# A change to a kernel

A Trainium2 kernel in raw Bass. Each change is traced through the code before it is run; then its result is given, and at the end why.

## The inputs

From the reference program:

~~~python
D_MODEL = 1024
BATCH = 1
SEQ = 256
DEPTH = 2
CHUNK = 64
N_META = 16
N_MIXERS = 2
EPS = 1e-6
GLA_HEADS = 4
GLA_KEY = D_MODEL // 2
GLA_DK = GLA_KEY // GLA_HEADS
GLA_DV = D_MODEL // GLA_HEADS
GLA_GATE_RANK = 16
GLA_TAU = 16.0
GLA_IN = 2 * GLA_KEY + 2 * D_MODEL
ATT_HEADS = 8
ATT_HEAD_DIM = D_MODEL // ATT_HEADS
KV_LATENT = 256
IDX_HEADS = 8
IDX_DIM = 64
TOPK_MAX = 256
Q_BLOCK = 128
DSA_IN = ATT_HEADS * ATT_HEAD_DIM + KV_LATENT + IDX_HEADS * IDX_DIM + IDX_DIM + IDX_HEADS
REL_BUCKETS = 32
REL_MAX_DIST = 128
D_FF = -(-(8 * D_MODEL) // (3 * 256)) * 256
N_GLA = (DEPTH + 1) // 2
N_DSA = DEPTH // 2
N_A = DEPTH // 2
N_B = DEPTH - N_A
LEFT_CHUNKS = 8
BAND = (LEFT_CHUNKS + 1) * CHUNK
PAD = LEFT_CHUNKS * CHUNK
D_RNN = D_MODEL
LRU_BLOCKS = 8
LRU_BW = D_RNN // LRU_BLOCKS
CONV_W = 4
LRU_C = 8.0
N_HEADS = 16
HEAD_DIM = D_MODEL // N_HEADS
MAX_REL = 2 * CHUNK
MIN_REL = -(CHUNK - 1)
NREL = MAX_REL - MIN_REL + 1
D_FF_2 = 4 * D_MODEL
def setup_inputs(seed=0):
    out = dict(first_inputs(seed))
    for name, value in second_inputs(seed + 1).items():
        if name != "x":
            out[name + "_2"] = value
    return out
def setup_inputs(seed=0):
    import zlib
    import numpy as np
    out = dict(_drawn_inputs(seed))
    spreads = {}
    factors = {'dsa_g_kv': 3.384,
     'a_b_gate_2': 8.0,
     'kv_norm_2': 4.582,
     'k_norm_2': 8.0,
     'b_norm_2': 8.0,
     'b_q_norm_2': 8.0,
     'b_rel_bias_2': 7.367}
    for name, (base, spread) in spreads.items():
        noise = np.random.default_rng([zlib.crc32(name.encode()), seed]).standard_normal(out[name].shape)
        drawn = base * np.exp(spread * noise) if base else spread * noise
        out[name] = __import__('jax').numpy.asarray(drawn.astype(out[name].dtype))
    for name, factor in factors.items():
        out[name] = (out[name] * factor).astype(out[name].dtype)
    return out
~~~

## The kernel

This version passes the check below. Parts that the changes do not touch are left out, as marked.

~~~python
from contextlib import ExitStack
import concourse.bass as bass
import numpy as np
from concourse import mybir
F32 = mybir.dt.float32
F32R = mybir.dt.float32r
BF16 = mybir.dt.bfloat16
ALU = mybir.AluOpType
ACT = mybir.ActivationFunctionType
AX = mybir.AxisListType
P = 128
D = 1024
KD = D // P
META = 16
SEQ = 256
T = META + SEQ
ROW = 320
LAST_ROW_SHIFT = 16
EPS = 1e-6
CHUNK = 64
GLA_HEADS, GLA_DK, GLA_DV, RANK = 4, 128, 256, 16
DV_TILES = GLA_DV // P
FF = 2816
FFT = FF // P
ATT_HEADS = 8
LATENT = 256
IDX_HEADS, IDX_DIM, TOPK = 8, 64, 64
FF2T = 4 * D // P
HEADS2, HD2 = 16, 64
NREL2 = 192
LRU_C = 8.0
# ... lines 32 to 38 stand in the diff
NEG_INADMISSIBLE = -1.0e38
NEG_TAKEN = -3.0e38
MASKED = -1.0e30
TILES = 8
RING = 4
WARM_UP = 14
AHEAD = 3
PHASES = [("a1", 1), ("k", 4), ("v", 8), ("q", 4), ("r", 8), ("gla_out", 8),
          ("ffn0_in", 2 * FFT), ("ffn0_out", 3 * KD),
          ("dsa_c", 3), ("dsa_qidx", 4), ("dsa_q", 4), ("uk", 2), ("uv", 2), ("dsa_q2nd", 4), ("dsa_out", 8),
          ("ffn1_in", 2 * FFT), ("ffn1_out", 3 * KD),
          ("lru_in", 18), ("lru_out", 8), ("mlp0_in", FF2T), ("mlp0_out", 4 * KD),
          ("k2", 8), ("q2", 8), ("v2", 8), ("o2", 8), ("mlp1_in", FF2T), ("mlp1_out", 4 * KD)]
LRU_IN = ["r0", "r1", "r2", "r3", "r4", "r5", "g0", "r6", "r7", "y0", "y1", "g1", "y2", "y3", "y4", "y5", "y6", "y7"]
LRU_BANK = {t: i for i, t in enumerate(t for t in LRU_IN if t[0] != "g")}
FIRST, UNITS = {}, 0
for _name, _n in PHASES:
    FIRST[_name] = UNITS
    UNITS += _n
MT_OF = [("k", 4), ("v", 8), ("q", 4), ("r", 8), ("gla_out", 8), ("ffn0_in", 44), ("ffn0_out", 8),
         ("dsa_c", 3), ("dsa_qidx", 4), ("dsa_q", 4), ("dsa_q2nd", 4), ("dsa_out", 8),
         ("ffn1_in", 44), ("ffn1_out", 8), ("lru_in", 16), ("lru_out", 8),
         ("mlp0_in", 32), ("mlp0_out", 8), ("k2", 8), ("q2", 8), ("o2", 8), ("mlp1_in", 32),
         ("mlp1_out", 8)]
# ... lines 63 to 75 left out
C_ID, C_GSEL, C_HSEL, C_PAIR, C_GBRD = 0, 128, 160, 288, 290
C_HBRD = C_GBRD + 512
NCONST = C_HBRD + 1024
def shape_constants():
    c = np.zeros((P, NCONST), np.float32)
    c[:, C_ID:C_ID + P] = np.eye(P)
    for m in range(KD):
        c[:, C_GSEL + 4 * m + m // 2] = 1.0
        for half in range(2):
            c[64 * half:64 * half + 64, C_HSEL + 16 * m + 2 * m + half] = 1.0
# ... lines 86 to 116 left out
def build(nc, hT, weights, cols, w_a2, bias1_rows, bias2_rows, constants, outT):
    ctx = ExitStack()
    with ctx:
# ... lines 120 to 141 left out
        con = sb("con", [P, NCONST])
# ... lines 143 to 151 left out
        ident = con[:, C_ID:C_ID + P]
# ... lines 153 to 242 left out
        v2 = get("v2", [P, 2, D])
        q2 = get("q2", [P, KD, SEQ])
        sq2 = get("sq2", [P, 4, SEQ])
# ... lines 246 to 248 left out
        hbrd = get("hbrd", [HEADS2, D], F32R)
        rstd_tok = get("rstd_tok", [P, 2])
        k2std = get("k2std", [HEADS2, SEQ])
        k2rs = get("k2rs", [HEADS2, SEQ])
        k2rs_hi = get("k2rs_hi", [HEADS2, SEQ], F32R)
        k2rs_lo = get("k2rs_lo", [HEADS2, SEQ], F32R)
        q2std = get("q2std", [HEADS2, 2, SEQ])
        q2rs = get("q2rs", [P, 2, 2 * HEADS2])
        gkq = get("gkq", [P, 1])
        bias2 = get("bias2", [P, HEADS2, SEQ])
        lg2 = get("lg2", [P, 2, 2, SEQ])
        pe2 = get("pe2", [P, 2, 2, SEQ])
        pn2 = get("pn2", [P, 2, 2, SEQ])
        pt2 = get("pt2", [P, 2, 2 * SEQ])
        nmx2 = get("nmx2", [P, 2 * HEADS2])
        rs2 = get("rs2", [P, 2 * HEADS2])
        ri2 = get("ri2", [P, 2 * HEADS2])
        o2_hi, o2_lo = xq_hi, xq_lo
        stack.close()
        def bank(name):
            return ctx.enter_context(nc.psum_tensor(name, [P, 512], F32))
        acc = [bank(f"acc{b}") for b in range(4)]
        stat = bank("stat")
        pa = [bank("pa0"), bank("pa1")]
# ... lines 273 to 279 stand in the diff
        raw_loaded = [sem(f"raw_loaded{s}") for s in range(RING)]
        hi_ready = sem("hi_ready")
        lo_ready = sem("lo_ready")
        units_used = sem("units_used")
        acc_free = sem("acc_free")
        h_loaded = [sem(f"h_loaded{n}") for n in range(4)]
        in_loaded = sem("in_loaded")
        setup = sem("setup")
        sq_ready = sem("sq_ready")
        sq_added = sem("sq_added")
        xhi_ready = sem("xhi_ready")
        x_ready = sem("x_ready")
        stat_ready = sem("stat_ready")
        std_ready = sem("std_ready")
        rstd_ready = sem("rstd_ready")
        dve_own = sem("dve_own")
        sems = {}
        def s_(name):
            if name not in sems:
                sems[name] = sem(name)
            return sems[name]
        own = [0]
        def own_wait(dve, ins):
            own[0] += 1
# ... lines 304 to 309 left out
        def tile_read(phase, n=0):
            return n + (MT[phase] + 1)
# ... lines 312 to 316 left out
        def _(sp):
# ... lines 318 to 327 left out
            sp.dma_start(con[:, :], constants).then_inc(in_loaded, 16)
# ... lines 329 to 347 left out
            for quarter in range(4):
                n = slice(2 * quarter, 2 * quarter + 2)
                sp.wait_ge(acc_free, tile_read("mlp1_out", 2 * quarter + 1))
# ... lines 351 to 353 left out
        def _(pool):
# ... lines 355 to 389 left out
            pool.wait_ge(units_used, FIRST["dsa_c"])
            pool.dma_start(bias1[:, :, :], bias1_rows)\
                .then_inc(s_("bias1_loaded"), 16)
            for t in range(2 * ATT_HEADS):
                hd, qt = t // 2, t % 2
                off, n = (P, T - P) if qt == 0 else (0, T)
                if t == 0:
                    pool.wait_ge(s_("bias1_loaded"), 16)
                if t < 2:
                    pool.wait_ge(s_("mask1_ready"), t + 1)
                if t >= 2:
                    pool.wait_ge(s_("logits1"), t - 1)
                pool.tensor_tensor(bm1[:, qt, 0:n], bias1[:, hd, off:off + n], mask1[:, qt, 0:n], ALU.add)\
                    .then_inc(s_("bm1_ready"), 1)
            for norm in ("ffn1", "final"):
                add_squares(norm, xt)
            for half in range(2):
                q = slice(4 * half, 4 * half + 4)
                pool.wait_ge(s_("gate_read"), 4 * half + 4)
                pool.wait_ge(s_("conv_ready"), 4 * half + 4)
                pool.tensor_tensor(b_s[:, q, :], gsig[:, q, SEQ:2 * SEQ], xc[:, q, :], ALU.mult).then_inc(s_("ix"), 1)
            for norm in ("mlp0", "att2"):
                add_squares(norm, xt)
# ... lines 413 to 419 stand in the diff
            for k in range(HEADS2):
                n = SEQ if k % 2 else P
                pool.wait_ge(s_("ri2_ready"), k + 1)
                if k >= 2:
                    pool.wait_ge(s_("ptr2"), k - 1)
                scale = ri2[:, 2 * k:2 * k + 2].rearrange("p (g a) -> p g a", a=1).to_broadcast([P, 2, n])
                pool.tensor_tensor(pn2[:, k % 2, :, 0:n], pe2[:, k % 2, :, 0:n], scale, ALU.mult)\
                    .then_inc(s_("norm2"), 1)
            add_squares("mlp1", xt)
        @block.scalar
        def _(act):
            def split_hi(u, slot, turns):
                act.wait_ge(raw_loaded[slot], 16 * (turns + 1))
                if not (isinstance(u, int) and u < RING):
                    act.wait_ge(units_used, u - RING + 1)
                nc.scalar.copy(w_hi[:, slot, :], w_raw[:, slot, :]).then_inc(hi_ready, 1)
            def ahead(phase, k, stride=0, i=0):
                b = FIRST[phase] + k + AHEAD
                if stride == 0:
                    if b < UNITS:
                        split_hi(b, b % RING, b // RING)
                else:
                    split_hi(b + stride * i, b % RING, b // RING + (stride // RING) * i)
# ... lines 443 to 447 left out
            def root(norm, tok):
                act.wait_ge(stat_ready, NORM[norm] + 1)
                nc.scalar.activation(std[:, tok], stat[:, 0:tok.stop - tok.start], ACT.Sqrt, bias=eps[:, 0:1], scale=1.0 / D)\
                    .then_inc(std_ready, 1)
            def residual(phase, kunits, gain, tok, hi=x_hi):
                for n in range(KD):
                    for k in range(kunits):
                        ahead(phase, kunits * n + k)
                    act.wait_ge(acc_free, tile_read(phase, n))
# ... lines 457 to 508 left out
            def silu_r(k):
                act.wait_ge(acc_free, tile_read("r", k))
# ... lines 511 to 524 left out
            nc.scalar.activation(o_std[:, :], stat[0:GLA_HEADS, 0:T], ACT.Sqrt, bias=eps[0:GLA_HEADS, 0:1],
# ... lines 526 to 533 left out
            def gated_mlp(layer, tok):
# ... lines 535 to 545 left out
                def silu(n, p):
                    act.wait_ge(acc_free, tile_read(ph, 2 * n))
# ... lines 548 to 572 left out
            for n in range(2):
                act.wait_ge(acc_free, tile_read("dsa_c", n))
# ... lines 575 to 578 left out
            nc.scalar.activation(std[:, :], stat[:, 0:T], ACT.Sqrt, bias=eps[:, 0:1], scale=1.0 / LATENT)\
# ... lines 580 to 585 left out
            def index_relu(t):
# ... lines 587 to 590 left out
                nc.scalar.activation(relu_s[:, t % 4, 0:n], pa[t % 2][:, 0:n], ACT.Relu, scale=IDX_DIM ** -0.5)\
# ... lines 592 to 654 left out
            nc.scalar.activation(std[:, xt], pa[0][:, 0:SEQ], ACT.Sqrt, bias=eps[:, 3:4], scale=1.0 / D)\
                .then_inc(s_("std_lru"), 1)
            act.wait_ge(stat_ready, NORM["final"] + 1)
            nc.scalar.activation(std_final[:, xt], stat[:, 0:SEQ], ACT.Sqrt, bias=eps[:, 0:1], scale=1.0 / D)\
                .then_inc(std_ready, 1)
            def first_tap(n):
                act.wait_ge(acc_free, tile_read("lru_in", LRU_BANK[f"r{n}"]))
# ... lines 662 to 686 left out
            def gelu(first, stop):
                act.wait_ge(acc_free, tile_read("lru_in", LRU_BANK[f"y{stop - 1}"]))
# ... lines 689 to 738 left out
            for pair in range(4):
                split_lru(26 + pair) if pair < 3 else None
                for n in (2 * pair, 2 * pair + 1):
                    act.wait_ge(acc_free, tile_read("lru_out", n))
                    make_x("mlp_norm0", n, xt, xs_hi)
                    square(n, xt)
            def relu_mlp(layer, norm):
                base = FF2T * layer
                ph = f"mlp{layer}_in"
                def lead(n, j):
                    act.wait_ge(s_("y2_ready"), n + (base + 1))
                    nc.scalar.copy(m_hi[:, bass.ds(n, 1), :], y2_s[:, j % 2:j % 2 + 1, :])\
                        .then_inc(s_("m_hi_ready"), 1)
                def step(i, j):
                    ahead(ph, j, 4, i)
                    if j or not isinstance(i, int):
                        lead(4 * i + (j - 1), j - 1)
                    else:
                        root(norm, xt)
                    act.wait_ge(acc_free, tile_read(ph, 4 * i + j))
                    nc.scalar.activation(y2_s[:, j % 2, :], y_s[:, j % 2, :], ACT.Square).then_inc(s_("y2_ready"), 1)
                for j in range(4):
                    step(0, j)
                with act.Fori(1, FF2T // 4) as i:
                    for j in range(4):
                        step(i, j)
                lead(FF2T - 1, 3)
            relu_mlp(0, "mlp0")
            residual("mlp0_out", 4, "kv_norm", xt, xs_hi)
            def square2(i, src):
# ... lines 769 to 774 stand in the diff
                ahead("k2", m)
                if m == 0:
                    root("att2", xt)
                nc.scalar.activation(xq_hi[:, m, :], h[:, m, xt], ACT.Copy, scale=col("b_norm", m))\
                    .then_inc(s_("xq_hi_ready"), 1)
                act.wait_ge(acc_free, tile_read("k2", m))
                square2(m, k2[:, m, :])
                if m == 0:
                    nc.scalar.copy(hsel[:, :], con[:, C_HSEL:C_HSEL + P]).then_inc(s_("hsel_ready"), 1)
                if m == 5:
                    nc.scalar.copy(hbrd[:, :], con[0:HEADS2, C_HBRD:C_HBRD + D]).then_inc(s_("hbrd_ready"), 1)
            def query_root(half):
                act.wait_ge(s_("q2ss_ready"), half + 1)
                nc.scalar.activation(q2std[:, half, :], query_bank[half][0:HEADS2, 0:SEQ], ACT.Sqrt,
                                     bias=eps[0:HEADS2, 1:2]).then_inc(s_("q2std_ready"), 1)
            def query_unit(m):
                ahead("q2", m)
                if m == 1:
                    act.wait_ge(s_("k2rs_ready"), 1)
                    nc.scalar.copy(k2rs_hi[:, :], k2rs[:, :]).then_inc(s_("k2rs_hi_ready"), 1)
                if m == 6:
                    query_root(0)
                act.wait_ge(acc_free, tile_read("q2", m))
                square2(KD + m, q2[:, m, :])
                if m == 0:
                    act.wait_ge(s_("k2ss_ready"), 1)
                    nc.scalar.activation(k2std[:, :], stat[0:HEADS2, 0:SEQ], ACT.Sqrt, bias=eps[0:HEADS2, 0:1],
                                         scale=1.0 / HD2).then_inc(s_("k2std_ready"), 1)
            def attention_step(t):
                if 3 <= t < HEADS2 + 3:
                    k = t - 3
                    act.wait_ge(s_("ptr2"), k + 1)
                    if k >= 2:
                        act.wait_ge(s_("pv2"), k - 1)
                    c = 2 * SEQ if k % 2 else 2 * P
                    nc.scalar.copy(pt2[:, k % 2, 0:c], pt[:, 0:c]).then_inc(s_("pt2_ready"), 1)
                if t < HEADS2:
                    n = SEQ if t % 2 else P
                    act.wait_ge(s_("max2"), t + 1)
                    if t >= 2:
                        act.wait_ge(s_("norm2"), t - 1)
                    for g in range(2):
                        ins = nc.scalar.activation(pe2[:, t % 2, g, 0:n], lg2[:, t % 2, g, 0:n], ACT.Exp,
                                                   bias=nmx2[:, 2 * t + g:2 * t + g + 1],
                                                   accum_out=rs2[:, 2 * t + g:2 * t + g + 1])
                    ins.then_inc(s_("exp2"), 1)
                if t >= 5 and t % 2:
                    m = (t - 5) // 2
                    act.wait_ge(s_("pv2"), 2 * m + 2)
                    nc.scalar.copy(o2_hi[:, m, :], acc[2 + m % 2][:, 0:SEQ]).then_inc(s_("o2_hi_ready"), 1)
            def evict_values(k):
                dims = slice(k // 2 * SEQ, (k // 2 + 1) * SEQ)
                act.wait_ge(units_used, FIRST["v2"] + k + 1)
                act.wait_ge(s_("rstd_turned"), 1)
                for b in range(2):
                    nc.scalar.activation(v2[:, b, dims], acc[0][:, b * SEQ:(b + 1) * SEQ], ACT.Copy,
                                         scale=rstd_tok[:, b:b + 1]).then_inc(s_("v2_copied"), 1)
# ... lines 832 to 849 stand in the diff
            relu_mlp(1, "mlp1")
            for k in range(4 * KD):
                ahead("mlp1_out", k)
        @block.tensor
        def _(pe):
            def unit(u, slot, out, xh, xl, tok, first, last, ntiles=TILES, k0=0, gate=None):
                pe.wait_ge(lo_ready, u + 1)
                for n in range(ntiles):
                    if gate is not None:
                        pe.wait_ge(gate[0], gate[1] + k0 + n + 1)
                    wh = w_hi[:, slot, n * P:(n + 1) * P]
                    wl = w_lo[:, slot, n * P:(n + 1) * P]
                    k = k0 + n
                    nc.tensor.matmul(out, wh, xh[:, k, tok], start=first and n == 0, stop=False)
                    nc.tensor.matmul(out, wh, xl[:, k, tok], start=False, stop=False)
                    ins = nc.tensor.matmul(out, wl, xh[:, k, tok], start=False, stop=last and n == ntiles - 1)
                return ins.then_inc(units_used, 1)
            def four(phase, k, mt, stride, i, xh, xl, tok, gate=None, kunits=1, ktail=TILES, norm=None, norm_at=0):
                n = tok.stop - tok.start
                for j in range(4):
                    m = mt + j + (4 * i if stride else 0)
                    if not (isinstance(m, int) and m < 4):
                        pe.wait_ge(acc_free, m - 3)
# ... lines 873 to 879 left out
            def sum_squares(norm, tok):
                if norm == "final":
                    pe.wait_ge(s_("sqg_added"), KD - 1)
                    nc.tensor.matmul(pa[0][:, 0:SEQ], ones[:, :], sqg_sum[:, tok], start=True, stop=True)\
                        .then_inc(s_("sumg_ready"), 1)
                pe.wait_ge(sq_added, (KD - 1) * (NORM[norm] + 1))
                nc.tensor.matmul(stat[:, 0:tok.stop - tok.start], ones[:, :], sqsum[:, tok], start=True, stop=True)\
# ... lines 887 to 893 left out
            def keep_warm(out, count):
                for _ in range(count):
                    nc.tensor.matmul(out[:, 0:P], ones[:, :], ones[:, :], start=True, stop=True)
            keep_warm(pt, WARM_UP)
            for n in range(TILES):
# ... lines 899 to 905 left out
                nc.tensor.matmul(pa[0][:, 0:T], wh, x_hi[:, n, allt], start=(n == 0), stop=False)
                nc.tensor.matmul(pa[0][:, 0:T], wh, x_lo[:, n, allt], start=False, stop=False)
                ins = nc.tensor.matmul(pa[0][:, 0:T], wl, x_hi[:, n, allt], start=False, stop=(n == TILES - 1))
            ins.then_inc(units_used, 1)
            four("k", 0, 0, 0, 0, x_hi, x_lo, allt, norm=("mix0", allt), norm_at=1)
            for k in range(8):
                u = FIRST["v"] + k
                pe.wait_ge(acc_free, MT["v"] + k - 3)
# ... lines 914 to 920 left out
            def project_r(k):
                pe.wait_ge(acc_free, tile_read("r", k - 2) if k >= 2 else tile_read("q", k))
                u = FIRST["r"] + k
                unit(u, u % RING, acc[k % 2][:, 0:T], x_hi, x_lo, allt, True, True)
            def to_tokens(i):
                lo, hi = TOKEN_TILES[i]
                for part, (src, first, out) in enumerate([(v_T, 0, pa[0]), (k_T, 0, pt), (v_T, 4, stat)]):
# ... lines 928 to 956 left out
            for k in range(4):
                u = FIRST["q"] + k
                pe.wait_ge(acc_free, MT["q"] + k - 3)
# ... lines 960 to 964 left out
            pe.wait_ge(acc_free, tile_read("q", 3))
# ... lines 966 to 984 left out
            for g in range(GLA_HEADS):
                ins = nc.tensor.matmul(stat[0:GLA_HEADS, 0:T], con[:, C_GSEL + 8 * g:C_GSEL + 8 * g + 4],
# ... lines 987 to 991 left out
            for g in range(GLA_HEADS):
                nc.tensor.matmul(spread_bank[g][:, 0:T], con[0:4, C_GBRD + P * g:C_GBRD + P * (g + 1)], o_rs[:, :],
# ... lines 994 to 1004 left out
            for j in range(3):
                u = FIRST["dsa_c"] + j
                pe.wait_ge(acc_free, MT["dsa_c"] + j - 3)
# ... lines 1008 to 1011 left out
            for n in range(2):
                pe.wait_ge(s_("csq_ready"), n + 1)
                ins = nc.tensor.matmul(stat[:, 0:T], ones[:, :], c_sq[:, n, :], start=(n == 0), stop=(n == 1))
            ins.then_inc(s_("css_ready"), 1)
            for j in range(4):
                u = FIRST["dsa_qidx"] + j
                pe.wait_ge(acc_free, MT["dsa_c"] + min(j, 2) + 1)
                unit(u, u % RING, acc[j][:, 0:SEQ], x_hi, x_lo, xt, True, True)
            for qt in range(2):
                ins = nc.tensor.transpose(pt[:, qt * IDX_HEADS:(qt + 1) * IDX_HEADS],
                                          widx_T[64:64 + IDX_HEADS, qt * P:(qt + 1) * P],
                                          con[64:64 + IDX_HEADS, C_ID + 64:C_ID + 64 + IDX_HEADS])
            ins.then_inc(s_("widx_psum"), 1)
            def project_query(m):
                if m < 4:
                    u, out = FIRST["dsa_q"] + m, acc[m]
                    pe.wait_ge(acc_free, MT["dsa_q"] + m - 3)
# ... lines 1029 to 1032 left out
            def index_scores(t):
# ... lines 1034 to 1040 left out
                nc.tensor.matmul(pa[t % 2][:, 0:n], qidx[p0:p0 + IDX_DIM, hd // 2, qt * P:(qt + 1) * P],
# ... lines 1042 to 1047 left out
            for i in range(8):
# ... lines 1049 to 1052 left out
                if k == 0:
                    pe.wait_ge(acc_free, MT["dsa_q"] + j + 1)
# ... lines 1055 to 1088 left out
            def scores1(t):
# ... lines 1090 to 1095 left out
                nc.tensor.matmul(pa[qt][:, 0:n], q1[:, hd, qt * P:(qt + 1) * P], kh[:, hd, 0:n],
# ... lines 1097 to 1111 left out
            def values1(t):
                hd, qt = t // 2, t % 2
                pe.wait_ge(s_("pt1_ready"), t + 1)
                if t == 0:
                    pe.wait_ge(acc_free, MT["dsa_q2nd"] + 4)
# ... lines 1117 to 1139 left out
            for e, item in enumerate(LRU_IN):
                u, k = FIRST["lru_in"] + e, int(item[1])
                if item[0] != "g":
                    b = LRU_BANK[item]
                    pe.wait_ge(acc_free, MT["lru_in"] + b - 3)
# ... lines 1145 to 1172 left out
            for k in range(4):
                u = FIRST["lru_out"] + k
                pe.wait_ge(lo_ready, u + 1)
                pe.wait_ge(s_("lr_ready"), k + 1)
                for m in range(KD):
                    if k == 0 and m % 2 == 0:
                        pe.wait_ge(acc_free, tile_read("lru_in", LRU_BANK["y4"] + m // 2))
                    ins = out_products(u, u % RING, m, m, k, k == 0, False)
                ins.then_inc(units_used, 1)
            for pair in range(4):
                u = FIRST["lru_out"] + 4 + pair
                pe.wait_ge(lo_ready, u + 1)
                for j in range(TILES):
                    k, m = 4 + j // 2, 2 * pair + j % 2
                    pe.wait_ge(s_("lr_ready"), k + 1)
                    ins = out_products(u, u % RING, j, m, k, False, j == TILES - 1)
                ins.then_inc(units_used, 1)
            def relu_mlp(layer, norm):
                ph = f"mlp{layer}_in"
                four(ph, 0, MT[ph], 4, 0, xs_hi, xs_lo, xt, (x_ready, 8 * XN[norm]), norm=(norm, xt))
                with pe.Fori(1, FF2T // 4) as i:
                    four(ph, 0, MT[ph], 4, i, xs_hi, xs_lo, xt)
                residual(f"mlp{layer}_out", m_hi, m_lo, st, 4, TILES, (s_("m_ready"), FF2T * layer))
            relu_mlp(0, "mlp0")
            def head_squares(i):
# ... lines 1198 to 1203 stand in the diff
                nc.tensor.matmul(out[0:HEADS2, 0:SEQ], sel, sq2_hi[:, i % 4, :], start=m == start, stop=False)
                nc.tensor.matmul(out[0:HEADS2, 0:SEQ], sel, sq2_lo[:, i % 4, :], start=False, stop=m == stop)                    .then_inc(s_("sq2_added"), 1)
            def spread_key_scale(m):
                if m >= 2:
                    pe.wait_ge(s_("k2n_ready"), m - 1)
                sel = hbrd[:, P * m:P * (m + 1)]
                if m == 0:
                    pe.wait_ge(s_("hbrd_ready"), 1)
                nc.tensor.matmul(pa[m % 2][:, 0:SEQ], sel, k2rs_hi[:, :], start=True, stop=False)
                nc.tensor.matmul(pa[m % 2][:, 0:SEQ], sel, k2rs_lo[:, :], start=False, stop=True)\
                    .then_inc(s_("k2rs_spread"), 1)
            for m in range(KD):
                u = FIRST["k2"] + m
                pe.wait_ge(acc_free, MT["k2"] + m - 3)
                unit(u, u % RING, acc[m % 4][:, 0:SEQ], xs_hi, xs_lo, xt, True, True,
                     gate=(x_ready, 8 * XN["att2"]) if m == 0 else None)
                if m == 0:
                    sum_squares("att2", xt)
                if m >= 3:
                    head_squares(m - 3)
                if m == 5:
                    for b in range(2):
                        ins = nc.tensor.transpose(pt[:, b * P:(b + 1) * P], rstd[:, META + b * P:META + (b + 1) * P],
                                                  ident)
                    ins.then_inc(s_("rstd_psum"), 1)
            def value_unit(k):
                u = FIRST["v2"] + k
                pe.wait_ge(lo_ready, u + 1)
                if k == 0:
                    pe.wait_ge(acc_free, tile_read("q2", 4))
                elif k % 2 == 0:
                    pe.wait_ge(s_("v2_copied"), k)
                for c in range(4):
                    n = 4 * (k % 2) + c
                    wh = w_hi[:, u % RING, 2 * c * P:2 * (c + 1) * P]
                    wl = w_lo[:, u % RING, 2 * c * P:2 * (c + 1) * P]
                    for b in range(2):
                        keys = slice(META + b * P, META + (b + 1) * P)
                        out = acc[0][:, b * SEQ:(b + 1) * SEQ]
                        nc.tensor.matmul(out, xs_hi[:, n, keys], wh, start=(n == 0 and b == 0), stop=False)
                        nc.tensor.matmul(out, xs_lo[:, n, keys], wh, start=False, stop=False)
                        ins = nc.tensor.matmul(out, xs_hi[:, n, keys], wl, start=False,
                                               stop=(n == KD - 1 and b == 1))
                ins.then_inc(units_used, 1)
            def scores2(t):
                m, qt = t // 2, t % 2
# ... lines 1250 to 1259 stand in the diff
                    nc.tensor.matmul(score2_bank[t][g][:, 0:n],
                                     q2[HD2 * g:HD2 * (g + 1), m, qt * P:(qt + 1) * P],
                                     k2[HD2 * g:HD2 * (g + 1), m, 0:n], start=True, stop=True).then_inc(s_("qk2"), 1)
            def transpose2(t):
                blocks = 2 if t % 2 else 1
                pe.wait_ge(s_("norm2"), t + 1)
                if t:
                    pe.wait_ge(s_("pt2_ready"), t)
                else:
                    pe.wait_ge(s_("q2rs_ready"), 1)
                for g in range(2):
                    for b in range(blocks):
                        c = (g * blocks + b) * P
                        ins = nc.tensor.transpose(pt[:, c:c + P], pn2[:, t % 2, g, b * P:(b + 1) * P], ident)
                ins.then_inc(s_("ptr2"), 1)
            def values2(t):
                m, qt = t // 2, t % 2
                blocks = qt + 1
                pe.wait_ge(s_("pt2_ready"), t + 1)
                pe.wait_ge(s_("v2_copied"), m // 2 * 2 + 2)
                if m >= 2 and qt == 0:
                    pe.wait_ge(s_("o2_ready"), m - 1)
                for g in range(2):
                    hd = 2 * m + g
                    for b in range(blocks):
                        c = (g * blocks + b) * P
                        ins = nc.tensor.matmul(acc[2 + m % 2][HD2 * g:HD2 * (g + 1), qt * P:(qt + 1) * P],
                                               v2[:, b, hd * HD2:(hd + 1) * HD2], pt2[:, qt, c:c + P],
                                               start=(b == 0), stop=(b == blocks - 1))
                ins.then_inc(s_("pv2"), 1)
            def attention_step(t):
                if t < HEADS2:
                    scores2(t)
                if 3 <= t < HEADS2 + 3:
                    transpose2(t - 3)
                if t >= 4:
                    values2(t - 4)
            def turn_query_roots(half):
                pe.wait_ge(s_("q2std_ready"), half + 1)
                for b in range(2):
                    ins = nc.tensor.transpose(query_bank[half][:, b * HEADS2:(b + 1) * HEADS2],
                                              q2std[:, half, b * P:(b + 1) * P], con[0:HEADS2, C_ID:C_ID + HEADS2])
                ins.then_inc(s_("q2std_turned"), 1)
            for m in range(KD):
                u = FIRST["q2"] + m
                pe.wait_ge(acc_free, MT["q2"] + m - 3)
                unit(u, u % RING, acc[m % 4][:, 0:SEQ], xq_hi, xq_lo, st, True, True,
                     gate=(s_("xq_ready"), 0) if m == 0 else None)
                if m == 0:
                    for i in (5, 6, 7):
                        head_squares(i)
                    pe.wait_ge(s_("sq2_added"), KD)
                    pe.nop().then_inc(s_("k2ss_ready"), 1)
                if m == 2:
                    pe.wait_ge(s_("rstd_turned"), 1)
                if m == 6:
                    pe.wait_ge(s_("k2std_ready"), 1)
                if m >= 2:
                    head_squares(KD + m - 2)
                if m == 2:
                    pe.wait_ge(s_("k2rs_lo_ready"), 1)
                if 2 <= m < 6:
                    spread_key_scale(2 * m - 4)
                    spread_key_scale(2 * m - 3)
                if m == 5:
                    pe.wait_ge(s_("sq2_added"), KD + 4)
# ... lines 1326 to 1334 stand in the diff
                    head_squares(2 * KD - 2)
                    head_squares(2 * KD - 1)
                    pe.wait_ge(s_("sq2_added"), 2 * KD)
                    pe.nop().then_inc(s_("q2ss_ready"), 1)
                if k == 1:
                    turn_query_roots(1)
                for _ in range(STEPS_AFTER_VALUES[k]):
                    attention_step(t)
                    t += 1
            def output_pair(n):
                pe.wait_ge(s_("o2_ready"), n + 1)
                if n == 0:
                    pe.wait_ge(s_("v2_copied"), KD)
                    pe.wait_ge(lo_ready, FIRST["o2"] + 2)
                for j in range(2):
                    u = FIRST["o2"] + j
                    out = acc[0][:, j * SEQ:(j + 1) * SEQ]
                    wh = w_hi[:, u % RING, n * P:(n + 1) * P]
                    wl = w_lo[:, u % RING, n * P:(n + 1) * P]
                    nc.tensor.matmul(out, wh, o2_hi[:, n, :], start=(n == 0 and j == 0), stop=False)
                    nc.tensor.matmul(out, wh, o2_lo[:, n, :], start=False, stop=False)
                    ins = nc.tensor.matmul(out, wl, o2_hi[:, n, :], start=False, stop=(n == KD - 1 and j == 1))
                    if n == KD - 1:
                        ins.then_inc(units_used, 1)
            for n in OUT_AFTER_STEP[HEADS2 - 1]:
                output_pair(n)
            for t in range(HEADS2, HEADS2 + 4):
                attention_step(t)
# ... lines 1363 to 1367 left out
            for j in range(4):
                u = FIRST["o2"] + 4 + j
                pe.wait_ge(acc_free, MT["o2"] + max(j + 1, 2))
# ... lines 1371 to 1373 left out
        def _(dve):
# ... lines 1375 to 1379 left out
            def ahead(phase, k, stride=0, i=0):
                b = FIRST[phase] + k + AHEAD
                if stride == 0:
                    if b < UNITS:
                        split_lo(b, b % RING)
                else:
                    split_lo(b + stride * i, b % RING)
# ... lines 1387 to 1389 left out
            def scaled(out, bank_ap, tok):
                return V.tensor_tensor(out, bank_ap, rstd[:, tok], ALU.mult).then_inc(acc_free, 1)
# ... lines 1392 to 1400 left out
            def residual(phase, kunits, gain, norm, tok, hi=x_hi, lo=x_lo):
                n_tok = tok.stop - tok.start
                for n in range(KD):
# ... lines 1404 to 1406 left out
                    V.tensor_tensor(h[:, n, tok], h[:, n, tok], acc[n % 4][:, 0:n_tok], ALU.add).then_inc(acc_free, 1)
# ... lines 1408 to 1445 left out
            V.tensor_tensor(a1_T[:, :], pa[0][0:RANK, 0:T], rstd[0:RANK, :], ALU.mult).then_inc(s_("a1_ready"), 1)
# ... lines 1447 to 1481 left out
            def copy_tokens(i):
                n = TOKEN_TILES[i][1] - TOKEN_TILES[i][0]
                for part, (to, first, bank_) in enumerate([(v_tok, 0, pa[0]), (k_tok, 0, pt), (v_tok, 512, stat)]):
# ... lines 1485 to 1552 left out
            def gated_mlp(layer, tok):
# ... lines 1554 to 1561 left out
                def turn(i):
                    for j in range(4):
# ... lines 1564 to 1572 left out
                        else:
# ... lines 1574 to 1576 left out
                            dve.wait_ge(acc_free, tile_read(ph, 4 * i + j))
# ... lines 1578 to 1592 left out
            for k in range(3):
# ... lines 1594 to 1596 left out
                else:
                    V.tensor_tensor(kidx[0:IDX_DIM, :], acc[k][0:IDX_DIM, 0:T], rstd[0:IDX_DIM, :], ALU.mult)\
                        .then_inc(s_("kidx_ready"), 1)
                    V.tensor_tensor(widx_T[64:64 + IDX_HEADS, :], acc[k][64:64 + IDX_HEADS, META:T],
                                    rstd[64:64 + IDX_HEADS, xt], ALU.mult).then_inc(acc_free, 1)
# ... lines 1602 to 1680 left out
            for t in range(2 * ATT_HEADS + 1):
                if t < 2 * ATT_HEADS:
# ... lines 1683 to 1688 left out
                    V.scalar_tensor_tensor(out=lg1[:, qt, 0:n], in0=pa[qt][:, 0:n], scalar=float(P) ** -0.5,
# ... lines 1690 to 1734 left out
            def tap(k, n):
                if k == 1:
                    dve.wait_ge(acc_free, tile_read("lru_in", LRU_BANK[f"r{n}"]))
# ... lines 1738 to 1869 left out
            for pair in range(4):
                unit_done("lru_out", 4 + pair)
                for n in (2 * pair, 2 * pair + 1):
                    V.tensor_tensor(h[:, n, xt], h[:, n, xt], acc[pair][:, n % 2 * SEQ:(n % 2 + 1) * SEQ], ALU.add)\
                        .then_inc(acc_free, 1)
# ... lines 1875 to 1878 left out
            def relu_mlp(layer, norm):
# ... lines 1880 to 1885 left out
                def turn(i):
                    for j in range(4):
                        unit_done(ph, j, 4, i)
                        V.scalar_tensor_tensor(out=y_s[:, j % 2, :], in0=acc[j][:, 0:SEQ], scalar=0.0, in1=rstd[:, xt],
                                               op0=ALU.max, op1=ALU.mult).then_inc(acc_free, 1)
# ... lines 1891 to 1918 left out
            def scale_key(m):
                dve.wait_ge(s_("k2rs_spread"), m + 1)
                V.scalar_tensor_tensor(out=k2[:, m, :], in0=k2[:, m, :], scalar=gkq[:, 0:1], in1=pa[m % 2][:, 0:SEQ],
                                       op0=ALU.mult, op1=ALU.mult).then_inc(s_("k2n_ready"), 1)
            def query_unit(m):
# ... lines 1924 to 1926 left out
                unit_done("q2", m)
                scaled(q2[:, m, :], acc[m % 4][:, 0:SEQ], xt)
# ... lines 1929 to 1935 left out
                ahead("q2", m)
            def query_scale(half):
                dve.wait_ge(s_("q2std_turned"), half + 1)
                V.reciprocal(q2rs[:, half, :], query_bank[half][:, 0:2 * HEADS2]).then_inc(s_("q2rs_ready"), 1)
                dve.wait_ge(s_("q2rs_ready"), half + 1)
# ... lines 1941 to 1944 left out
            def attention_step(t):
                if t < HEADS2:
                    m, qt = t // 2, t % 2
                    n = SEQ if qt else P
                    off = SEQ - n
                    dve.wait_ge(s_("qk2"), 2 * t + 2)
                    if t >= 2:
                        dve.wait_ge(s_("exp2"), t - 1)
                    for g in range(2):
                        hd = 2 * m + g
                        ins = V.scalar_tensor_tensor(out=lg2[:, qt, g, 0:n], in0=score2_bank[t][g][:, 0:n],
                                                     scalar=q2rs[:, m // 4, qt * HEADS2 + hd:qt * HEADS2 + hd + 1],
                                                     in1=bias2[:, hd, off:off + n], op0=ALU.mult, op1=ALU.add)
                    ins.then_inc(s_("logits2"), 1)
                if 1 <= t <= HEADS2:
                    k = t - 1
                    dve.wait_ge(s_("exp2"), k + 1)
                    V.reciprocal(ri2[:, 2 * k:2 * k + 2], rs2[:, 2 * k:2 * k + 2]).then_inc(s_("ri2_ready"), 1)
                if t < HEADS2:
                    dve.wait_ge(s_("logits2"), t + 1)
                    V.tensor_reduce(nmx2[:, 2 * t:2 * t + 2], lg2[:, qt, :, 0:n], AX.X, ALU.max, negate=True)\
                        .then_inc(s_("max2"), 1)
                if t >= 6 and t % 2 == 0:
                    trail_heads((t - 6) // 2)
            t = 0
            for m in range(KD):
                query_unit(m)
# ... lines 1972 to 1987 stand in the diff
                unit_done("o2", max(m, 1))
                src = acc[0][:, m * SEQ:(m + 1) * SEQ] if m < 2 else acc[m % 4][:, 0:SEQ]
                V.tensor_tensor(h[:, m, xt], h[:, m, xt], src, ALU.add).then_inc(acc_free, 1)
                ahead("o2", m)
                make_x_lo("mlp_norm1", m, xt, XN["mlp1"], xs_hi, xs_lo)
            relu_mlp(1, "mlp1")
            for n in range(KD):
                for k in range(4):
                    ahead("mlp1_out", 4 * n + k)
                unit_done("mlp1_out", 4 * n + 3)
                last = V.tensor_tensor(h[:, n, xt], h[:, n, xt], acc[n % 4][:, 0:SEQ], ALU.add).then_inc(acc_free, 1)
def pack(w):
    k, m = w.shape
    return w.reshape(k // P, P, m // P, P).transpose(2, 0, 1, 3)
def units(tiles):
    n = tiles.shape[0] // TILES
    return tiles.reshape(n, TILES, P, P).transpose(0, 2, 1, 3).reshape(n, P, TILES * P)
def weight_stream(inp):
    out = np.zeros((UNITS, P, TILES * P), np.float32)
    def put(phase, tiles):
        flat = tiles.reshape(-1, P, P)
        u = units(flat)
        out[FIRST[phase]:FIRST[phase] + len(u)] = u
# ... lines 2011 to 2051 left out
    put("v2", pack(inp["w_kv_2"])[KD:].reshape(4, 2, 2, 4, P, P).transpose(0, 2, 3, 1, 4, 5))
    put("q2", pack(inp["b_w_q_2"][0]))
# ... lines 2054 to 2108 left out
~~~

## The check

Each version is built for the chip and then run in the instruction-level simulator with its race detector on. The run must end, and the outputs must be finite and agree with the reference within bounds. A version can fail by a data race, a semaphore race, a deadlock, NaN or inf, wrong values, a read of memory that it has not written, or a refusal by the build. The simulator fills memory that was never written with NaN and refuses most reads of bytes that still belong to an earlier tile.

## Change 1, to the kernel above

~~~diff
--- before.py
+++ after.py
@@ -32,7 +32,8 @@
 CHUNKS = [(0, META)] + [(META + CHUNK * c, META + CHUNK * (c + 1)) for c in range(SEQ // CHUNK)]
 TOKEN_TILES = [(0, META), (META, META + P), (META + P, T)]
 CHUNK_TILE = [(0, 0), (1, 0), (1, CHUNK), (2, 0), (2, CHUNK)]
-STEPS_AFTER_VALUES = [1, 1, 2, 2, 2, 2, 2, 2]
+STEPS_AFTER_VALUES = [0, 2, 2, 2, 3, 2, 3, 2]
+LATE_SQUARES = 2 * KD - 2
 SPLIT_AFTER_STEP = [3, 6]
 OUT_AFTER_STEP = {15: (0,), 16: (1, 2), 17: (3, 4), 18: (5,), 19: (6, 7)}
 LINE1 = 400
@@ -273,7 +274,7 @@
         pt = bank("pt")
         spread_bank = [pa[0], pt, acc[2], acc[3]]
         gate_bank = [pa[0], pa[1], pt, stat]
-        score2_bank = [[pa[0], pa[1]] if t < 4 or t % 2 == 0 else [stat, acc[1]] for t in range(HEADS2)]
+        score2_bank = [[pa[0], pa[1]] if t % 2 == 0 else [stat, acc[1]] for t in range(HEADS2)]
         query_bank = [pt, stat]
         trans1 = [pt, stat]
         state_bank = [[acc[2], acc[3]], [pa[0], pa[1]], [pt, stat], [pa[0], pa[1]], [pt, stat]]
@@ -413,7 +414,7 @@
             pool.wait_ge(units_used, FIRST["k2"])
             pool.dma_start(bias2[:, :, :], bias2_rows)\
                 .then_inc(s_("bias2_loaded"), 16)
-            for i in range(2 * KD):
+            for i in range(LATE_SQUARES):
                 pool.wait_ge(s_("sq2_hi_ready"), i + 1)
                 pool.tensor_tensor(sq2_lo[:, i % 4, :], sq2[:, i % 4, :], sq2_hi[:, i % 4, :].bitcast(F32),
                                    ALU.subtract).then_inc(s_("sq2_lo_ready"), 1)
@@ -769,6 +770,8 @@
                 if i >= 4:
                     act.wait_ge(s_("sq2_added"), i - 3)
                 nc.scalar.activation(sq2[:, i % 4, :], src, ACT.Square).then_inc(s_("sq2_ready"), 1)
+                if i >= LATE_SQUARES:
+                    return
                 act.wait_ge(s_("sq2_ready"), i + 1)
                 nc.scalar.copy(sq2_hi[:, i % 4, :], sq2[:, i % 4, :]).then_inc(s_("sq2_hi_ready"), 1)
             for m in range(KD):
@@ -832,18 +835,18 @@
             t = 0
             for m in range(KD):
                 query_unit(m)
-                if m >= 6:
-                    attention_step(t)
-                    t += 1
             for k in range(KD):
-                ahead("v2", k)
                 if k == 1:
                     query_root(1)
+                if STEPS_AFTER_VALUES[k] == 0:
+                    ahead("v2", k)
+                if k % 2:
+                    evict_values(k)
                 for step in range(STEPS_AFTER_VALUES[k]):
                     attention_step(t)
                     t += 1
-                    if k % 2 and step == 0:
-                        evict_values(k)
+                    if step == 0:
+                        ahead("v2", k)
             for t in range(t, HEADS2 + 5):
                 attention_step(t)
             residual("o2", 1, "mlp_norm1", xt, xs_hi)
@@ -1198,6 +1201,11 @@
                 m = i % KD
                 out, start, stop = (stat, 0, KD - 1) if i < KD else (pt, 0, 3) if m < 4 else (stat, 4, KD - 1)
                 sel = hsel[:, 16 * m:16 * m + 16]
+                if i >= LATE_SQUARES:
+                    pe.wait_ge(s_("sq2_ready"), i + 1)
+                    nc.tensor.matmul(out[0:HEADS2, 0:SEQ], con[:, C_HSEL + 16 * m:C_HSEL + 16 * m + 16], sq2[:, i % 4, :],
+                                     start=False, stop=m == stop).then_inc(s_("sq2_added"), 1)
+                    return
                 if i == 0:
                     pe.wait_ge(s_("hsel_ready"), 1)
                 pe.wait_ge(s_("sq2_lo_ready"), i + 1)
@@ -1250,10 +1258,11 @@
                 n = SEQ if qt else P
                 if t == 0:
                     pe.wait_ge(s_("k2n_ready"), KD)
-                if t == 5:
+                if t == 1:
                     pe.wait_ge(s_("q2rs_ready"), 2)
+                    pe.wait_ge(acc_free, tile_read("q2", 5))
                 elif t:
-                    pe.wait_ge(s_("logits2"), t if t < 5 else t - 1)
+                    pe.wait_ge(s_("logits2"), t - 1)
                 if t % 2 == 0:
                     pe.wait_ge(acc_free, tile_read("q2", m))
                 for g in range(2):
@@ -1326,9 +1335,7 @@
                     pe.nop().then_inc(s_("q2ss_ready"), 1)
                 if m == 6:
                     turn_query_roots(0)
-                if m >= 6:
-                    attention_step(m - 6)
-            t = 2
+            t = 0
             for k in range(KD):
                 value_unit(k)
                 if k == 0:
@@ -1972,16 +1979,16 @@
                 if m == 6:
                     query_scale(0)
                     dve.wait_ge(s_("bias2_loaded"), 16)
-                if m >= 6:
+            for k in range(KD):
+                if STEPS_AFTER_VALUES[k] == 0:
+                    ahead("v2", k)
+                if k == 1:
+                    query_scale(1)
+                for step in range(STEPS_AFTER_VALUES[k]):
                     attention_step(t)
                     t += 1
-            for k in range(KD):
-                ahead("v2", k)
-                if k == 1:
-                    query_scale(1)
-                for _ in range(STEPS_AFTER_VALUES[k]):
-                    attention_step(t)
-                    t += 1
+                    if step == 0:
+                        ahead("v2", k)
             for t in range(t, HEADS2 + 5):
                 attention_step(t)
             for m in range(KD):
~~~

### Trace

1. Hunks in order.
   - Constants: `STEPS_AFTER_VALUES` becomes [0,2,2,2,3,2,3,2]; new `LATE_SQUARES` = 14.
   - `score2_bank`: every odd t now uses stat and acc[1], t=1 and t=3 included.
   - Pool: the `sq2_lo` loop runs 14 trips instead of 16.
   - Scalar `square2`: for i = 14, 15 it returns after the Square, with no `sq2_hi` copy.
   - Scalar loop: no steps inside the q2 units; `evict_values` moves before the steps, `ahead("v2", k)` after the first step.
   - PE `head_squares`: i = 14, 15 use an fp32 matmul of `con` and `sq2`.
   - PE `scores2`: t=1 waits for `q2rs_ready` 2 and the acc_free count of q2 tile 5; other t wait for `logits2` t-1.
   - PE loop: steps removed at m=6, 7; t starts at 0.
   - Vector loop: same schedule as scalar.

2. Do the three engines make the same steps? The new sum is 0+2+2+2+3+2+3+2 = 16. The old one was 14 plus the two at m=6, 7. After k=7 every engine stands at t=16; scalar and vector run on to 20, and PE runs `range(HEADS2, HEADS2 + 4)`, 16 to 19. `OUT_AFTER_STEP[15]` still follows step 15. The counts agree.

3. Late squares, slots. i=14 uses slot 2, i=15 slot 3. `act.wait_ge(s_("sq2_added"), i - 3)` gives 11 and 12, so squares 10 and 11 are already added. Their adds waited for `sq2_lo_ready`, so Pool's read of `sq2[:, 2, :]` for i=10 is over as well. The reader is PE after `sq2_ready` i+1, that is 15 and 16, and one `sq2_ready` is still incremented per square. No i=16 overwrites a slot. Does PE wait for a `sq2_lo_ready` above 14? Only i≤13 reaches that wait. `sq2_hi_ready` stops at 14 and Pool asks up to 14. No wait starves in the printed code.

4. Late squares, operands. `con` comes from `sb("con", [P, NCONST])` and `sq2` from `get("sq2", [P, 4, SEQ])`, with no dtype given, unlike their F32R neighbours; Pool subtracts `sq2_hi...bitcast(F32)` from `sq2`, which fits F32. An fp32 `con` stationary slice is already used with `C_GSEL`. Columns for m=6: 160+96 to 160+112 = 256:272; for m=7: 272:288, inside C_HSEL's 128 columns and the source of `hsel`. `con` arrives by the DMA on `in_loaded`, and PE has used it for the group sums and transposes long before. Output is stat[0:16, 0:256], 1 KiB of one bank.

5. Accumulation in stat. For i≥12, start is m==4 and stop m==7. PE calls `head_squares(KD + m - 2)` for m=2..7, so i=8..13; then i=14, 15 after `value_unit(0)`. The first product at i=12 has start, the later ones not, including the fp32 pair. The Trainium skill's PSUM page says a matmul without `first_mm` adds where the bit is set; nothing else with start writes stat between them, since step 0 now comes later and uses pa0 and pa1. `sq2_added` reaches 16, and the wait for `2 * KD` precedes the nop on `q2ss_ready`, so that increment does not run ahead of the matmuls.

   Values: sums of hi+lo times ones become fp32 squares times ones. The same quantity.

6. Stat as score bank at t=1. Chain: q2ss_ready 2, `query_root(1)` reads stat, `q2std_ready` 2, `turn_query_roots(1)` writes stat, `q2std_turned` 2, `V.reciprocal(q2rs[:, 1, :], stat)` increments `q2rs_ready` to 2. Scores at t=1 wait for exactly 2. The bank is free.

7. acc[1] at t=1. Its last q2 users are m=1 and m=5; `tile_read("q2", 5)` waits for the vector read of m=5. Value units write acc[0] only, and values2 writes acc[2] and acc[3]. Closed.

8. Could t=1 without a `logits2` wait overwrite live scores? t=0 wrote pa0/pa1, t=1 writes stat/acc1. t=2 rewrites pa after `logits2` 1 (logits of t=0 done); t=3 rewrites stat after 2; t=4 after 3; t=15 after 14. Each is two steps back on its bank pair, and t-1 counts steps 0..t-2. pa at t=0: `k2n_ready` KD covers the last key scaling read. q2 tile m is covered at even t; odd t uses the same m.

9. acc[2] and acc[3] at values2(0), step 4. Were q2 tiles 6 and 7 read? The vector engine reads them in `query_unit` 6 and 7, before `query_scale(1)` in its strict FIFO, and PE has passed `q2rs_ready` 2 at t=1; the increments on that one in-order engine cover the earlier acc reads. pt at transpose2(0), step 3: `q2rs_ready` 1 covers the read of `query_bank[0]`.

10. Deadlock, k=0 and 1. Scalar: ahead(v2,0) splits v2 unit 3 and needs `units_used` v2+0, met by q2 unit 7. Then `query_root(1)` needs PE's k=0 squares, which need scalar squares 14, 15, already issued. Then `evict_values(1)` needs v2 units 0 and 1 used; unit 1 was split by ahead(q2,6). On PE `value_unit(1)` precedes `turn_query_roots(1)`, so no circle. Then scalar step 0 needs `max2` 1, from vector step 0 after `query_scale(1)`, from PE step 0. PE step 1 needs q2rs 2, before vector step 0. Closed.

11. Deadlock with `ahead` after the first step. Vector's split presumably waits for scalar's hi copy (its body is left out). Scalar's ahead(v2,k) comes after scalar step t0, which needs `max2` t0+1; vector gives that within step t0, before its own ahead. Scalar t0 also needs ptr2 t0-2 and, for odd t≥5, pv2 t0-3, both made by PE step t0, whose waits include logits2 t0-1, norm2 t0-2, pt2_ready t0-3: all older steps. Pool norm k=t0-2 needs ri2_ready t0-1 and ptr2 t0-3, also older.
   PE value_unit(k) needs the split by ahead(v2,k-3), so unit 4 needs ahead(v2,1), made after step 0. The slot wait in ahead(v2,k) is units_used v2+k, unit k-1. No cycle.

12. Evictions, with numbers. evict(3) runs after scalar steps 0..3; PE runs value_unit(3) after its steps 0..3, with no further scalar need. evict(5) follows steps 0..8; PE steps 6, 7, 8 run values2 2, 3, 4, and t=4 (m=2) needs `v2_copied` 4, given by evict(3). k=6 has steps 11..13, values2 7, 8, 9: m=4 needs 6, given by evict(5), which also admits value_unit(6). k=7: steps 14, 15, values2 10, 11, m=5, needs 6. Step 16: m=6 needs 8, given by evict(7). output_pair(0) wants `v2_copied` 8 and lo_ready o2+2, split by ahead(v2,6). All are met.

13. acc[0] reuse: value_unit(2) waits for `v2_copied` 2, both copies of evict(1); scalar's evict waits for units_used of both halves. No PE write meets the read. `bias2_loaded` is still waited for by vector at m=6, before any logits. Aliases made by `get` are left out; logits of step 0 follow the late squares on PE through `qk2`, so a reuse of `sq2` there would be ordered too.

14. Weighing. No fault appears in the printed lines. The riskiest new access is the t=1 score write into stat and acc[1], closed by `pe.wait_ge(s_("q2rs_ready"), 2)` and `pe.wait_ge(acc_free, tile_read("q2", 5))`. Next is the fp32 pair joining the F32R group, closed by `sq2_ready` i+1 and start=False. What remains is unseen users of `sq2_hi_ready` or `SPLIT_AFTER_STEP`. The forecast is a pass.

Verdict before the run: it passes the check (chance of passing: 90 in 100).

### Result

The version passed the check.

## Why change 1 passed

A near version deadlocked:

~~~text
DeadlockException: Deadlock detected!
simulate(): machine quiescent with 13 timeline(s) still parked — deadlock:
  Core 0: DVE waits for ACT, ACT waits for DVE.
  The program has branches, so an instruction said to be still to come may never run.
  Core 0: DVE is stuck at I-11936 (TensorTensor, kernel.py:1385): hi_ready (Sem104) is 306 and must be >= 307. ACT I-2032 (TensorCopy, kernel.py:436) would add 1, but comes 3 instructions after I-2028, where ACT is stuck; 51 more instructions would add to it.
[cut]
~~~

From that version to this one:

~~~diff
--- before.py
+++ after.py
@@ -1981,10 +1981,13 @@
                     dve.wait_ge(s_("bias2_loaded"), 16)
             for k in range(KD):
-                ahead("v2", k)
+                if STEPS_AFTER_VALUES[k] == 0:
+                    ahead("v2", k)
                 if k == 1:
                     query_scale(1)
-                for _ in range(STEPS_AFTER_VALUES[k]):
+                for step in range(STEPS_AFTER_VALUES[k]):
                     attention_step(t)
                     t += 1
+                    if step == 0:
+                        ahead("v2", k)
             for t in range(t, HEADS2 + 5):
                 attention_step(t)
~~~

The risk lies in splitting a weight unit on two engines. Vector waits for scalar's `w_hi` copy (`hi_ready`), while scalar's `attention_step(t)` waits for `max2` from vector's same step. So vector must not place `ahead("v2", k)` before the first step of k while scalar places it after that step. The same side on both engines avoids this.

This version keeps the same side. Both call it after step 0 of the group, or directly when `STEPS_AFTER_VALUES[k] == 0`.

The near version kept vector's `ahead("v2", k)` before the steps. Counting PHASES gives FIRST["v2"] = 302, so `hi_ready` 307 means unit 306 = 302 + 1 + 3, the `ahead` of k=1. Vector waits there, so it reaches neither `query_scale(1)` nor step 0. The copy that scalar owes comes after its step 0, and the message puts it 3 instructions past the one where scalar is stuck. The message does not name that wait; likely it is `act.wait_ge(s_("max2"), t + 1)` at t=0. At k=0 both engines split before any step, so unit 305 passed.

The deciding rule comes from the code and its semaphore counts: each in-order engine must reach its increment before waiting on the other's later one. The original kernel put `ahead` first on both engines.

On a chip. No chip run of this version is shown, and a pass in the simulator leaves that open.

The trace in hindsight. The forecast was right. Step 11 decided it: scalar's `ahead` needs `max2` t0+1, and vector "gives that within step t0, before its own ahead". The near run is exactly the case where that order is reversed. Step 11 took the wait of `split_lo` as "presumably", its body being left out; the message confirms vector waiting on `hi_ready`. Step 13 left the aliases made by `get` open, and step 14 the unseen users of `sq2_hi_ready` and `SPLIT_AFTER_STEP`; the pass settles these for the simulator only. The recounted values hold: 16 steps, `v2_copied` 4, 6 and 8, and `lo_ready` o2+2 from `ahead("v2", 6)`.

To carry over. When a weight split shared by two engines is moved relative to steps in which those engines also wait on each other, check at the first group that has a step that the engine waiting for the copy does not wait before that step while the engine making the copy makes it only after.
